# A change to a kernel

A Trainium2 kernel in raw Bass. Each change is traced through the code before it is run; then its result is given, and at the end why.

## The inputs

From the reference program:

~~~python
D_MODEL = 1024
BATCH = 1
SEQ = 256
DEPTH = 2
GRID_W = 64
CTX_LEN = 256
HEAD_DIM = 64
ROPE_THETA = 10000.0
NORM_EPS = 1e-6
Q_BLOCK = 128
A_HEADS = 8
A_KV_HEADS = 2
A_Q_W = A_HEADS * HEAD_DIM
A_KV_W = A_KV_HEADS * HEAD_DIM
B_HEADS = 8
B_Q_LORA = 384
B_KV_LORA = 256
B_NOPE = 64
B_ROPE = 32
B_V = 64
C_HEADS = 8
C_W = C_HEADS * HEAD_DIM
C_DECAY_LORA = 64
C_AAA_LORA = 64
C_GATE_LORA = 128
C_GN_EPS = 64e-5
D_HEADS = 8
D_W = D_HEADS * HEAD_DIM
NA_ROWS = 8
NA_COLS = 16
N_BRANCH = 4
BRANCH_W = 512
D_FF = 4 * D_MODEL
A_IN = A_Q_W + 2 * A_KV_W
B_IN = B_Q_LORA + B_KV_LORA + B_ROPE
C_IN = 3 * C_W + 2 * C_DECAY_LORA + 2 * C_AAA_LORA + C_GATE_LORA
D_IN = 3 * D_W
GATE_IN = N_BRANCH * D_MODEL
N_IN = A_IN + B_IN + C_IN + D_IN + GATE_IN
kernel_name = 'hybrid_prefix_flow_block'
~~~

The reference program's inputs, by name, type and shape:

~~~text
x: float32 [1, 256, 1024]
c: float32 [1, 1024]
ctx: float32 [1, 256, 1024]
c_ctx: float32 [1024]
w_ada: float32 [2, 1024, 6144]
b_ada: float32 [2, 6144]
g_norm1: float32 [2, 1024]
g_norm2: float32 [2, 1024]
w_in: float32 [2, 1024, 8992]
a_q_gain: float32 [2, 64]
a_k_gain: float32 [2, 64]
b_q_gain: float32 [2, 384]
b_kv_gain: float32 [2, 256]
b_w_q_up: float32 [2, 384, 768]
b_w_kv_up: float32 [2, 256, 1024]
c_mu: float32 [2, 1920]
c_w0: float32 [2, 2, 512]
c_w_decay: float32 [2, 2, 64, 512]
c_a0: float32 [2, 2, 512]
c_w_aaa: float32 [2, 2, 64, 512]
c_w_gate: float32 [2, 128, 512]
c_k_k: float32 [2, 512]
c_k_a: float32 [2, 512]
c_r_k: float32 [2, 8, 64]
c_gn_w: float32 [2, 512]
c_gn_b: float32 [2, 512]
d_rel_bias: float32 [2, 8, 15, 31]
w_branch: float32 [2, 4, 512, 1024]
w_out: float32 [2, 1024, 1024]
w_mlp1: float32 [2, 1024, 4096]
w_mlp2: float32 [2, 4096, 1024]
g_final: float32 [1024]
~~~

## The kernel

This version passes the check below. Parts that the changes do not touch are left out, as marked.

~~~python
import numpy as np
from contextlib import ExitStack
import concourse.bass as bass
from concourse import mybir
P = 128
D_MODEL, DEPTH = 1024, 2
CTX, SEQ = 256, 256
T = CTX + SEQ
KT = D_MODEL // P
D_FF = 4 * D_MODEL
HEADS, HD = 8, 64
PAIRS = HEADS // 2
B_QL, B_KVL, B_NOPE, B_ROPE = 384, 256, 64, 32
B_QD = B_NOPE + B_ROPE
# ... lines 15 to 28 left out
N_MERGE, N_OUT, N_UP, N_DOWN = 48, 8, 32, 32
N_PANELS = N_ADA + N_C + N_A + N_B + N_D + N_MERGE + N_OUT + N_UP + N_DOWN
P_ADA, P_C, P_A, P_B, P_D, P_MERGE, P_OUT, P_UP, P_DOWN = (
# ... lines 32 to 42 left out
G_ID, G_ONE, G_BLK, G_EPS = 0, P, 2 * P, 3 * P
# ... lines 44 to 157 left out
    tok = np.arange(SEQ)
    pos = (tok // GRID_W, tok % GRID_W)
    def rotary(base, width, perm, cos, sin):
        half = width // 4
# ... lines 162 to 177 left out
        before = (i < t_) if d == 0 else (i > t_)
        at = d * R_DIR
# ... lines 180 to 196 left out
class Stage:
    def __init__(self, name, steps, turns=None, **parts):
        self.name, self.steps, self.turns, self.parts, self.placed = name, steps, turns, parts, 0
def build(nc, x_t, c_cols, panels, vectors, small_b, small_c, bias_d, const_g, const_t, const_r, out_t):
# ... lines 201 to 211 left out
        def at(self, n):
            return self.base + n
    def sem(name, total=None):
        base = totals.get(name, 0)
        if total is not None:
            totals[name] = base + total
        return Sem(name, base if total is not None else 0)
    own = {}
    def link(e, instruction):
        step = own[id(e)]
        step[1] += 1
        instruction.then_inc(step[0], 1)
        e.wait_ge(step[0], step[1])
# ... lines 225 to 228 left out
        def take(self, e, n=None):
            n = self.filled if n is None else n
            self.filled = n + 1
            freed = self.free.at(max(n + 1 - len(self.banks), 0))
            if freed > 0:
                e.wait_ge(self.free.h, freed)
            return psum[:, self.banks[n % len(self.banks)], :]
        def arrived(self, e, n=None):
            n = self.emptied if n is None else n
            self.emptied = n + 1
            e.wait_ge(self.full.h, self.full.at(n + 1))
            return psum[:, self.banks[n % len(self.banks)], :]
# ... lines 241 to 253 left out
        def take(self, e, n):
            t = self.turn[n]
            if t >= 2:
                e.wait_ge(Turns.free[t % 2].h, t // 2)
            return psum[:, 6 + t % 2, :]
        def arrived(self, e, n):
            t = self.turn[n]
            e.wait_ge(Turns.full.h, t + 1)
            return psum[:, 6 + t % 2, :]
# ... lines 263 to 266 left out
    psum = ctx.enter_context(nc.psum_tensor("psum", [P, 8, 512], f32))
# ... lines 268 to 273 left out
    mod = sb("modulation", DEPTH * 48 * 2)[:, :].rearrange("p (l j s) -> p l j s", l=DEPTH, s=2)
# ... lines 275 to 279 left out
    norm_cols = sb("norm_cols", 8)
# ... lines 281 to 283 left out
    eps, gn_eps = gc[:, G_EPS:G_EPS + 1], gc[:, G_EPS + 1:G_EPS + 2]
# ... lines 285 to 297 left out
    def carver(at, end=None):
        pos = [at]
        def take(*shape):
            ap = carve(pos[0], *shape)
            n = 1
            for s in shape:
                n *= s
            pos[0] += n
            assert end is None or pos[0] <= end, (pos[0], end)
            return ap
        return take, pos
# ... lines 309 to 313 left out
        def take(self, l, at):
            n = len(self.order)
            self.order.append((l, at))
            return ring[:, n % SLOTS, :, :], panel_in[n % SLOTS], 16 * (n // SLOTS + 1)
    panel_in = [sem(f"panel_in_{s}") for s in range(SLOTS)]
    panels_begun = sem("panels_begun")
    early_in = [sem(f"early_in_{g}") for g in range(4)]
    early = carve(EARLY, 16, PANEL).rearrange("p n (k m) -> p n k m", k=KT)
    stream = Panels()
    def mm(out, lhsT, rhs, start, stop, check=False):
        return nc.tensor.matmul(out, lhsT, rhs, start=start, stop=stop, skip_group_check=check)
    def idle(n):
        for _ in range(n):
            yield
    def panel_fm(e, banks, l, at, src, tok, ready=None, n=None):
        ps = banks.take(e, n)
        w, slot_in, n_in = stream.take(l, at)
# ... lines 331 to 344 left out
        def wait(self, e, k):
            if k not in self.skipped:
                e.wait_ge(self.act.h, self.act.at(k + 1 - sum(t < k for t in self.skipped)))
            if k in self.tiles:
                e.wait_ge(self.dve.h, self.dve.at(self.tiles.index(k) + 1))
    def panel_tm(e, banks, l, at):
        ps = banks.take(e)
        w, slot_in, n_in = stream.take(l, at)
# ... lines 353 to 363 left out
    mod_ready = sem("mod_ready")
    def stage_start():
        silu_done, c_tanh, padded = sem("silu_done"), sem("c_tanh"), sem("c_padded")
        def pool(e):
            e.dma_start(csil[:, 0, :], c_cols).then_inc(c_in.h, 16)
            e.dma_start(gc[:, :], const_g).then_inc(small_in.h, 16)
            e.dma_start(vec[:, :, :], vectors.rearrange("l p n -> p l n")).then_inc(small_in.h, 16)
            nc.gpsimd.memset(csil_wide, 0.0).then_inc(padded.h, 1)
            yield
        def act(e):
            e.wait_ge(c_in.h, c_in.at(16))
            nc.scalar.activation(csil[:, 1, :], csil[:, 0, :], ACT.Tanh, scale=0.5).then_inc(c_tanh.h, 1)
            yield
# ... lines 377 to 392 left out
        def pe(e):
            e.wait_ge(silu_done.h, silu_done.at(1))
            e.wait_ge(small_in.h, small_in.at(32))
            yield
# ... lines 397 to 430 left out
        def act(e):
            for n, g in enumerate(groups):
                yield from idle(4 if late else 3)
                ps = rows.arrived(e, row_of(n))
                nc.scalar.activation(ada_rows[:, g % 2, :], ps[:, :P], ACT.Copy).then_inc(rows.freed(row_of(n)), 1)
                yield from idle(1 if late else 2)
# ... lines 437 to 458 left out
    def token_sums(bank, src, n, first):
        for tt in range(n // P):
            p = mm(psum[:, bank, 2 * tt:2 * tt + 2], src[:, tt * P:(tt + 1) * P], ones[:, 0:2], first and tt == 0, not first, check=True)
        return p
    def stage_squares(name, acc, bank, base):
        squared, added = sem(name + "_squared", KT), sem(name + "_added", KT - 2)
        def act(e):
            e.wait_ge(small_in.h, small_in.at(32))
            nc.scalar.activation(norm_cols[:, 0:1], eps, ACT.Sqrt)
            for k in range(KT):
                if k % 4 == 0:
                    e.wait_ge(x_in[k // 4].h, 16)
                nc.scalar.activation(h[:, k, :], x[:, k, :], ACT.Square).then_inc(squared.h, 1)
            yield
            yield
        def pe(e):
            yield
            e.wait_ge(added.h, added.at(KT - 2))
            token_sums(bank, acc, T, True)
            e.wait_ge(squared.h, squared.at(KT))
            token_sums(bank, h[:, KT - 1, :], T, False).then_inc(base.h, 1)
            yield
        def dve(e):
            for k in range(1, KT - 1):
                e.wait_ge(squared.h, squared.at(k + 1))
                if k > 1:
                    e.wait_ge(added.h, added.at(k - 1))
                nc.vector.tensor_tensor(acc, h[:, 0, :] if k == 1 else acc, h[:, k, :], ALU.add).then_inc(added.h, 1)
            yield
            yield
        return Stage(name, 2, pe=pe, act=act, dve=dve)
    def stage_scale(name, l, tok, bank, sums_full, final=False, share=None):
# ... lines 491 to 494 left out
        def act(e):
            e.wait_ge(sums_full.h, sums_full.at(1))
            nc.scalar.activation(cols, psum[:, bank, :2 * n // P], ACT.Sqrt, bias=eps, scale=1.0 / D_MODEL).then_inc(rooted.h, 1)
            yield
            yield
        def pe(e):
            yield
            e.wait_ge(inverted.h, inverted.at(1))
            for tt in range(n // P):
                p = mm(psum[:, bank, tt * P:(tt + 1) * P], norm_cols[:, 2 * tt:2 * tt + 1].broadcast_to([P, P]), ident, True, True)
            p.then_inc(spread_out.h, 1)
            yield
        def dve(e):
# ... lines 508 to 511 left out
            for k in range(KT):
# ... lines 513 to 517 left out
                if share and k in share[0].tiles:
                    ready, of, which = share
# ... lines 520 to 539 left out
    def stage_attention(kind, l, q_of, k_of, v_of, out, bias, prob, probT, begin):
# ... lines 541 to 550 left out
        def pe(e):
            for s in range(n_items + 3):
                if s < n_items:
                    g, qt = items[s]
                    t, half, nk = groups[g]
# ... lines 556 to 561 left out
                if s >= 3 and (s - 3) % 2 == 1:
                    n = s - 3
                    g = items[n][0]
                    t, half, nk = groups[g]
# ... lines 566 to 583 left out
        def dve(e):
            for s in range(n_items + 3):
                if s < n_items:
                    g, qt = items[s]
                    t, half, nk = groups[g]
# ... lines 589 to 605 left out
                if s >= 3 and (s - 3) % 2 == 1:
                    g = items[s - 3][0]
                    t, half, nk = groups[g]
# ... lines 609 to 636 left out
    def stage_a(l, at, ready, loadable, turned):
# ... lines 638 to 642 left out
        proj, sums, rots, vb = (Banks("a_" + n, b, t) for n, b, t in
                                (("proj", [0, 1, 2], 5), ("sums", [3], 5), ("rots", [4], 5), ("values", [5], 1)))
        squared, normed, rotated = sem("a_squared", 5), sem("a_normed", 5), sem("a_rotated", 5)
        def pool(e):
            e.wait_ge(loadable[0].h, loadable[0].at(loadable[1]))
            e.dma_start(consts, const_t).then_inc(consts_t_in.h, 16)
            yield from idle(50)
# ... lines 650 to 716 left out
    def stage_b(l, at, loadable):
# ... lines 718 to 727 left out
        ups = (("nope", 0), ("rope", 0), ("nope", 1), ("turn", 0), ("rope", 1), ("nope", 2), ("turn", 1), ("nope", 3))
        taken = {u: 11 + n for n, u in enumerate(ups)}
        groups = ((0, 3, B_QL, "b_q", nq), (3, 2, B_KVL, "b_kv", T))
        squared, normed, rotated, k_filled, added, inverted = (sem("b_" + n, t) for n, t in (
            ("squared", 5), ("normed", 5), ("rotated", 3), ("k_filled", 1), ("added", 1), ("inverted", 2)))
        width = [nq] * 3 + [T] * 3
        def pool(e):
            e.wait_ge(loadable[0].h, loadable[0].at(loadable[1]))
            e.dma_start(small, small_b[l]).then_inc(small_b_in.h, 16)
            yield from idle(15)
            e.wait_ge(squared.h, squared.at(2))
            nc.gpsimd.tensor_tensor(sq[:, 0, :nq], sq[:, 0, :nq], sq[:, 1, :nq], ALU.add).then_inc(added.h, 1)
            yield from idle(39)
            e.wait_ge(rotated.h, rotated.at(1))
            for hd in range(8):
                p = nc.gpsimd.tensor_copy(k[64:96, hd, :], kr[64:96, :])
            p.then_inc(k_filled.h, 1)
            yield from idle(15)
        def pe(e):
            def sums(g):
# ... lines 748 to 810 left out
        def act(e):
            def root(g):
                _, _, wide, _, nw = groups[g]
# ... lines 814 to 865 left out
        def dve(e):
# ... lines 867 to 870 left out
            def normalise(g):
                j0, n, _, gain, nw = groups[g]
# ... lines 873 to 897 left out
            for kind, j in ups:
                if kind == "turn":
# ... lines 900 to 902 left out
                    for i in range(4):
                        part = slice(32 * i, 32 * i + 32)
# ... lines 905 to 920 left out
        def pool(e):
            e.wait_ge(up_done[0].h, up_done[0].at(up_done[1]))
            e.dma_start(bias, bias_d[l].rearrange("a p h k -> p a h k")).then_inc(bias_in.h, 16)
            yield from idle(96)
        def pe(e):
            for j in range(8):
                yield from panel_fm(e, b, l, P_D + j, h, qw if j < 4 else full_row)
            for j in range(4):
                yield from panel_tm(e, b, l, P_D + 8 + j)
        def act(e):
            e.wait_ge(a_done[0].h, a_done[0].at(a_done[1]))
            for j in range(12):
                yield from idle(7)
                ps = b.arrived(e)
                if j < 4:
                    nc.scalar.activation(q[:, j, :], ps[:, :nq], ACT.Copy, scale=HD ** -0.5).then_inc(b.free.h, 1)
                elif j < 8:
                    nc.scalar.activation(k[:, j - 4, :], ps, ACT.Copy).then_inc(b.free.h, 1)
                else:
                    nc.scalar.activation(v[:, :, j - 8, :], ps.rearrange("p (a b) -> p a b", a=4), ACT.Copy).then_inc(b.free.h, 1)
                yield
# ... lines 942 to 946 left out
    def stage_branch(l, i, tok, src, y, gate, part, src_ready=None):
        n = tok.stop - tok.start
        place = MERGE_ORDER.index(i)
# ... lines 950 to 953 left out
        def pe(e):
            for mp in range(KT // 2):
                for g in range(2):
                    yield from panel_fm(e, turns, l, P_MERGE + 12 * place + 3 * mp + g, h, tok, n=gate_of(2 * mp + g))
                w, slot_in, n_in = stream.take(l, P_MERGE + 12 * place + 3 * mp + 2)
# ... lines 959 to 970 left out
        def act(e):
            for mp in range(KT // 2):
                for g in range(2):
                    yield from idle(7)
                    m = 2 * mp + g
                    ps = turns.arrived(e, gate_of(m))
                    if m >= 2:
                        turns.wait_freed(e, prod_of(m - 2))
                    nc.scalar.activation(gate[:, g, :n], ps[:, :n], ACT.Tanh, scale=0.5).then_inc(turns.freed(gate_of(m)), 1)
                    yield
                yield from idle(8)
# ... lines 982 to 1001 left out
    def stage_c(l, at, panels_of, v_read=None, loadable=None):
        pad, kept_part = at["c_pad"], at["c_kept"]
        first = n_mixed[0]
# ... lines 1005 to 1010 left out
        two = lambda a: a.rearrange("p (s t) -> p s t", s=2)
        def pool(e):
            if lora:
                e.wait_ge(loadable[0].h, loadable[0].at(loadable[1]))
                e.dma_start(at["c_small"], small_c[l]).then_inc(rwkv_in.h, 16)
                e.dma_start(at["c_consts"], const_r).then_inc(rwkv_in.h, 16)
                nc.gpsimd.memset(pad.rearrange("p a s t -> p (a s t)"), 0.0).then_inc(borders.h, 1)
            yield from idle(steps)
        def pe(e):
            for n, (j, _) in enumerate(panels_of):
                yield from panel_fm(e, turns, l, P_C + j, h, mid if lat_only(j) else full_row, n=n)
            yield from idle(2 * lora)
# ... lines 1023 to 1070 left out
    def stage_pair(l, ft, at, z, lora, n_z, lora_ready, attended=None):
# ... lines 1072 to 1100 left out
        half = (slice(0, 64), slice(64, 128))
# ... lines 1102 to 1104 left out
        both = lambda a: a.unsqueeze(1).broadcast_to([P, 2, T])
# ... lines 1106 to 1173 left out
        def prep_act(e):
# ... lines 1175 to 1184 left out
            nc.scalar.activation(norms[0], psum[:, 3, 0:8], ACT.Sqrt).then_inc(s_root.h, 1)
# ... lines 1186 to 1208 left out
        def prep_dve(e):
# ... lines 1210 to 1235 left out
            nc.vector.tensor_tensor(dl_i[:, 4:7, 1], mid_d[:, 1, 7:4:-1], mid_d[:, 1, 6:3:-1], ALU.add).then_inc(s_dl.h, 1)
            yield
            nc.vector.tensor_tensor(L3, L3, mid_d.unsqueeze(3).broadcast_to([P, 2, NCH, CHUNK]), ALU.subtract).then_inc(s_mid.h, 1)
# ... lines 1239 to 1265 left out
            nc.vector.tensor_tensor(kssum, ka[:, 0, :], ka[:, 1, :], ALU.add).then_inc(s_kak.h, 1)
# ... lines 1267 to 1405 left out
        def core_act(e):
# ... lines 1407 to 1421 left out
            for j in range(1, LEVELS):
                bb = 2 if j % 2 else 0
                e.wait_ge(b_full.h, b_full.at(j))
                nc.scalar.activation(B[:, :, :T // 2], psum[:, bb:bb + 2, :T // 2], ACT.Copy).then_inc(b_copied.h, 1)
# ... lines 1426 to 1438 left out
            for n in range(2):
                e.wait_ge(pu_full.h, pu_full.at(n + 1))
                nc.scalar.activation(flat4(pu[:, 0, 4 * n:4 * n + 4]), psum[:, 2 * n, :], ACT.Copy)
                nc.scalar.activation(flat4(pu[half[1], 1, 4 * n:4 * n + 4]), psum[half[0], 2 * n + 1, :], ACT.Copy).then_inc(pu_copied.h, 1)
# ... lines 1443 to 1460 left out
        def core_dve(e):
# ... lines 1462 to 1496 left out
            for n in range(2):
                e.wait_ge(pu_full.h, pu_full.at(n + 1))
                nc.vector.tensor_copy(flat4(pu[half[0], 1, 4 * n:4 * n + 4]), psum[half[1], 2 * n + 1, :]).then_inc(pu_crossed.h, 1)
            yield
            pieces = lambda n: psum[:, 2 * n:2 * n + 2, :].rearrange("p d (c a t) -> p d c a t", c=4, a=2)
            for n in range(2):
                e.wait_ge(gq_full.h, gq_full.at(n + 1))
                part = slice(4 * n, 4 * n + 4)
# ... lines 1505 to 1525 left out
        core = Stage(f"core{l}{ft}", RAW + LEVEL_STEPS + JOIN + SCAN, pe=core_pe, act=core_act, dve=core_dve, pool=core_pool)
# ... lines 1527 to 1543 left out
        def close_act(e):
            e.wait_ge(y_full.h, y_full.at(1))
            nc.scalar.activation(y, psum[:, 4, rows], ACT.Copy).then_inc(y_copied.h, 1)
# ... lines 1547 to 1549 left out
            nc.scalar.activation(sq[:, :n_y], y, ACT.Square).then_inc(s_ysq.h, 1)
            yield
            e.wait_ge(s_var.h, s_var.at(1))
            nc.scalar.activation(norms[1][:, :n_y // CHUNK], psum[:, 4, 0:n_y // CHUNK], ACT.Sqrt, bias=gn_eps, scale=1.0 / HD).then_inc(s_std.h, 1)
            yield
            yield from idle(CLOSE - 4)
        def close_dve(e):
            e.wait_ge(y_copied.h, y_copied.at(1))
            nc.vector.tensor_tensor(y, y, psum[:, 5, rows], ALU.add).then_inc(y_sum.h, 1)
            yield
            e.wait_ge(s_mean.h, s_mean.at(1))
            nc.vector.scalar_tensor_tensor(y, psum[:, 4, :n_y], -1.0 / HD, y, ALU.mult, ALU.add).then_inc(s_cent.h, 1)
# ... lines 1562 to 1581 left out
    def residual(e, outs, m, l, scale, tok, done):
# ... lines 1583 to 1587 left out
        p.then_inc(outs.free.h, 1)
    def stage_out(l, tok, y, summed, reloaded, scanned, acc):
        n = tok.stop - tok.start
        outs = Banks("outs", [4, 5], KT)
        squared, added, sums_full = sem("out_squared", KT), sem("out_added", KT - 2), sem("norm_sums", 1)
        def sum_up(e):
            e.wait_ge(added.h, added.at(KT - 2))
            token_sums(6, acc[:, :n], n, True)
            e.wait_ge(squared.h, squared.at(KT))
            token_sums(6, h[:, KT - 1, tok], n, False).then_inc(sums_full.h, 1)
        def add(e, k):
            e.wait_ge(squared.h, squared.at(k + 1))
            if k > 1:
                e.wait_ge(added.h, added.at(k - 1))
            nc.vector.tensor_tensor(acc[:, :n], h[:, 0, tok] if k == 1 else acc[:, :n], h[:, k, tok], ALU.add).then_inc(added.h, 1)
        def pool(e):
            if reloaded is not None:
                e.wait_ge(scanned.h, scanned.at(1))
                e.dma_start(x, x_t.rearrange("(k p) t -> p k t", p=P)).then_inc(reloaded.h, 16)
            yield from idle(8 * KT + 1)
        def pe(e):
            for m in range(KT):
                ps = outs.take(e)
                w, slot_in, n_in = stream.take(l, P_OUT + m)
                e.wait_ge(slot_in.h, n_in)
                for k in range(KT):
# ... lines 1614 to 1616 left out
                    if k == 0:
                        p.then_inc(panels_begun.h, 1)
                    if k == KT - 1:
                        p.then_inc(outs.full.h, 1)
# ... lines 1621 to 1623 left out
        def act(e):
            nc.scalar.activation(norm_cols[:, 0:1], eps, ACT.Sqrt)
            for m in range(KT):
                yield from idle(7)
                e.wait_ge(outs.free.h, outs.free.at(m + 1))
                nc.scalar.activation(h[:, m, tok], x[:, m, tok], ACT.Square).then_inc(squared.h, 1)
                yield
            yield
        def dve(e):
            if reloaded is not None:
                e.wait_ge(reloaded.h, 16)
            e.wait_ge(mod_ready.h, mod_ready.at(4 * l + 2))
            for m in range(KT):
                yield from idle(7)
                if m >= 2:
                    add(e, m - 1)
                residual(e, outs, m, l, lambda m, s: half_gate[:, l, m, s:s + 1], tok, None)
                yield
            yield
# ... lines 1643 to 1650 stand in the diff
            e.wait_ge(squared.h, squared.at(KT))
            token_sums(6, h[:, KT - 1, tok], n, False).then_inc(sums_full.h, 1)
        def add(e, k):
            e.wait_ge(squared.h, squared.at(k + 1))
            if k > 1:
                e.wait_ge(added.h, added.at(k - 1))
            nc.vector.tensor_tensor(acc[:, :n], h[:, 0, tok] if k == 1 else acc[:, :n], h[:, k, tok], ALU.add).then_inc(added.h, 1)
        def pe(e):
            for j in range(N_UP):
                yield from panel_fm(e, ups, l, P_UP + j, h, tok, ready if j == 0 else None)
            for m in range(KT):
                ps = outs.take(e)
                for q in range(4):
                    w, slot_in, n_in = stream.take(l, P_DOWN + 4 * m + q)
                    e.wait_ge(slot_in.h, n_in)
                    for k in range(KT):
                        if m == 0:
                            e.wait_ge(hid_ready.h, hid_ready.at(8 * q + k + 1))
                        p = mm(ps[:, :n], w[:, k, :], hid[:, 8 * q + k, :n], q == 0 and k == 0, q == 3 and k == 7)
                        if k == 0:
                            p.then_inc(panels_begun.h, 1)
                p.then_inc(outs.full.h, 1)
# ... lines 1673 to 1675 left out
        def act(e):
            for j in range(N_UP):
                yield from idle(7)
                ps = ups.arrived(e)
                if j >= 2:
                    e.wait_ge(hid_ready.h, hid_ready.at(j - 1))
                nc.scalar.activation(relu[:, j % 2, :n], ps[:, :n], ACT.Relu).then_inc(ups.free.h, 1)
                yield
            for m in range(KT):
                e.wait_ge(outs.free.h, outs.free.at(m + 1))
                nc.scalar.activation(h[:, m, tok], x[:, m, tok], ACT.Square).then_inc(squared.h, 1)
                yield
            yield
        def dve(e):
            for j in range(N_UP):
                yield from idle(7)
                e.wait_ge(ups.free.h, ups.free.at(j + 1))
                r = relu[:, j % 2, :n]
                nc.vector.tensor_tensor(hid[:, j, :n], r, r, ALU.mult).then_inc(hid_ready.h, 1)
                yield
            e.wait_ge(mod_ready.h, mod_ready.at(4 * l + 4))
            for m in range(KT):
                if m >= 2:
                    add(e, m - 1)
                residual(e, outs, m, l, lambda m, s: mod[:, l, 40 + m, s:s + 1], tok, None)
# ... lines 1701 to 1706 stand in the diff
        if stage.turns is not None:
            for step in range(stage.placed, stage.placed + n):
                stage.turns.passed(step)
        stage.placed += n
        if n:
            plan.append((stage, n))
        return n
    def barrier():
        plan.append((None, 0))
    def fill(atoms, n):
        while n > 0 and atoms:
            done = place(atoms[0][0], min(n, atoms[0][1]))
# ... lines 1719 to 1728 left out
    def layout(l):
        ow = T if l < DEPTH - 1 else SEQ
        at = {}
        take, pos = carver(KT * T)
# ... lines 1733 to 1736 left out
        take, pos = carver(one)
# ... lines 1738 to 1742 left out
        if l < DEPTH - 1:
            early, _ = carver(0, KT * T)
            lora, _ = carver(KT * T, KT * T + 12 * T)
            side, _ = carver(KT * T + 20 * T, KT * T + 28 * T)
            late, _ = carver(0, KT * T)
            at["d_q"], at["d_k"] = late(4, T), late(4, T)
            at["d_v"] = carve(KT * T + 20 * T, 4, 4, P)
        else:
            start = pos[0]
            early, pos = carver(start)
            lora, _ = carver(KT * T, KT * T + KT * ow + 4 * ow)
            side = early
            late, _ = carver(start)
# ... lines 1756 to 1760 left out
        late_lora = lora if l < DEPTH - 1 else early
# ... lines 1762 to 1767 left out
        if l < DEPTH - 1:
            places = [(0, KT * T, ("p_bk", "p_ar0")), (KT * T + KT * ow + 4 * ow, one, ("p_ar1",)),
                      (one, ARENA, [n for n in names if n not in ("p_bk", "p_ar0", "p_ar1")])]
        else:
            b_k, prob, t_consts = one + 8192, one + N_SB + 8 * ow + 8 * T + 4 * 512, start - N_TC - 2 * SEQ
            late_end = start + 4 * ow + 4 * T + 4 * 512
            places = [(one, b_k, ("p_bk", "p_ar0", "p_ar1", "p_X", "p_kk", "p_rs")),
                      (b_k, prob, ("c_rkv", "c_pad", "p_cols", "p_nrm")),
                      (prob, t_consts, ("p_m13", "p_vt", "p_bm", "p_kt")),
                      (t_consts, start, ("c_small",)),
                      (start, late_end, ("p_kssum", "p_lw", "p_Le")),
                      (late_end, ARENA, ("c_consts", "c_lora", "c_kept"))]
        for begin, end, group in places:
            take, _ = carver(begin, end)
# ... lines 1782 to 1788 stand in the diff
    rstd0 = carve(KT * T, T)
    place(stage_start())
    squares = stage_squares("x", rstd0, 0, start_sums)
    first = stage_ada(0, range(0, 4), ROW3, TURN3)
    place(squares, 1)
    place(first, 5)
    place(squares)
    stage, scaled = stage_scale("norm1_0", 0, full_row, 0, start_sums)
    place(stage, 1)
    place(first, 5)
    place(stage)
    place(first)
    ready = Ready("norm", (), ())
    stage = stage_modulate("norm1_0", 0, 0, full_row, scaled, ready)
    place(stage)
    loadable = (mod_ready, 1)
    def layer(l, ready, loadable, behind):
        tok = full_row if l < DEPTH - 1 else mid
        at = layout(l)
        off = tok.start
        stage, begin_a = stage_a(l, at, ready, loadable, [s.parts["turned"] for s in behind])
# ... lines 1810 to 1814 left out
        for _ in range(2):
# ... lines 1816 to 1818 left out
        att, a_done, _ = stage_attention("A", l, lambda t, i, qt: at["a_q"][64 * i:64 * i + 64, t, qt * P - off:(qt + 1) * P - off],
# ... lines 1820 to 1822 left out
        rest = [whole(b_stage)]
        weave(att, rest, [2 if l < DEPTH - 1 else 3] * att.steps)
        fill(rest, 1000)
        att, b_done, _ = stage_attention("B", l, lambda t, i, qt: at["b_q"][:B_QD, 2 * t + i, qt * P - off:(qt + 1) * P - off],
# ... lines 1827 to 1830 left out
        rest = [whole(d_stage)]
        weave(att, rest, [5] * att.steps)
        fill(rest, 1000)
        att, _, d_done = stage_attention("D", l, lambda t, i, qt: at["d_q"][64 * i:64 * i + 64, t, qt * P - off:(qt + 1) * P - off],
# ... lines 1835 to 1840 left out
        merge, _ = stage_branch(l, 0, tok, at["o_a"], at["y"], at["gate"], at["part"])
        lora_stage, _, lora_ready = stage_c(l, at, lora_panels, loadable=b_done)
        first_stage, n_z, _ = stage_c(l, at, panels_of(0))
        if l < DEPTH - 1:
            rest = [whole(merge)]
            weave(att, rest, [5] * att.steps)
            fill(rest, 1000)
            barrier()
            place(lora_stage)
            place(first_stage)
            attended = None
        else:
            rest = [whole(lora_stage), whole(first_stage)]
            weave(att, rest, [5] * att.steps)
            fill(rest, 1000)
            attended = d_done
        pairs, projected = [], [None]
        for p in range(PAIRS):
            if p:
                stage, n_z, _ = stage_c(l, at, panels_of(p), pairs[p - 2][4] if p > 1 else None)
# ... lines 1861 to 1867 stand in the diff
            for mp in range(KT // 2):
                for n in range(3):
# ... lines 1870 to 1876 stand in the diff
        if group:
            others.append([group.pop(), 1])
        others.insert(0, whole(projected[1]))
        weave(pairs[0][0], others, [2 if l < DEPTH - 1 else 3] * PREP)
        assert projected[1].placed == projected[1].steps
        total = sum(n for _, n in others) + 8 * 6
        given = 0
        for p in range(PAIRS):
            prep, core, close = pairs[p][:3]
            share = total * (p + 1) // PAIRS - given
            given += share
            if 0 < p < PAIRS - 1:
                others.insert(1 if others[0][1] < 8 else 0, whole(projected[p + 1]))
            for tick, n in enumerate(spread(share, CORE_FILL)):
# ... lines 1891 to 1893 left out
                if p < PAIRS - 1 and tick > RAW + LEVEL_STEPS:
                    while projected[p + 1].placed < projected[p + 1].steps:
                        fill(others, 1)
                    place(pairs[p + 1][0], 1 if tick == RAW + LEVEL_STEPS + 1 else 2)
                fill(others, n)
        scanned, closed = pairs[-1][3], pairs[-1][5]
        stage, summed = stage_branch(l, 2, tok, at["o_c"], at["y"], at["gate"], at["part"], closed)
        others.append([stage, 16])
        weave(pairs[-1][2], others, [2] * CLOSE)
        fill(others, 1000)
        place(stage)
        stage, sums = stage_out(l, tok, at["y"], summed, x_again if l == 0 else None, scanned, at["rstd"])
# ... lines 1906 to 1912 stand in the diff
        place(norm)
        for stage in behind:
# ... lines 1915 to 1930 stand in the diff
            place(norm)
            place(behind[0], 3)
            norm = stage_modulate("norm1_1", 1, 0, full_row, scaled, ready)
        else:
            behind = []
            norm, ready = stage_scale("final", l, tok, 6, sums, final=True)
        place(norm)
        return ready, loadable, behind
    behind = []
    for l in range(DEPTH):
        ready, loadable, behind = layer(l, ready, loadable, behind)
    stage_end = sem("stage_end")
    ENGINES = 4
    n_barriers = sum(s is None for s, _ in plan)
    def run(eng, key):
        own[id(eng)] = [sem(key + "_steps").h, 0]
        programs, ended, n_end = {}, {}, 0
        for stage, n in plan:
            if stage is None:
# ... lines 1950 to 1960 left out
    with ctx, nc.Block() as block:
        @block.tensor
        def _(eng):
            run(eng, "pe")
        @block.scalar
        def _(eng):
            run(eng, "act")
        @block.vector
        def _(eng):
            run(eng, "dve")
        @block.gpsimd
        def _(eng):
            run(eng, "pool")
        @block.sync
        def _(eng):
# ... lines 1976 to 1979 left out
            for n, (l, i) in enumerate(stream.order):
                slot = n % SLOTS
                if n >= SLOTS:
                    eng.wait_ge(panels_begun.h, n - SLOTS + 2)
                eng.dma_start(ring[:, slot, :, :], panels[l, i].rearrange("p (k m) -> p k m", k=KT)).then_inc(panel_in[slot].h, 16)
            for k in range(KT):
                eng.wait_ge(ready.h, ready.at(k + 1))
                eng.dma_start(out_t[k * P:(k + 1) * P, :], h[:, k, mid]).then_inc(sem("stored").h, 16)
            eng.wait_ge(sem("stored").h, 16 * KT)
# ... lines 1989 to 2012 left out
~~~

## The check

Each version is built for the chip and then run in the instruction-level simulator with its race detector on. The run must end, and the outputs must be finite and agree with the reference within bounds. A version can fail by a data race, a semaphore race, a deadlock, NaN or inf, wrong values, a read of memory that it has not written, or a refusal by the build. The simulator fills memory that was never written with NaN and refuses most reads of bytes that still belong to an earlier tile. The race detector takes semaphore waits and drains, with what follows from them, as order. Queue order serves between TensorE's matmuls and transposes, except in the row-tile case below; on another engine it does not order a compute instruction's write after an earlier compute instruction's read, whatever the distance. It also counts as data races, when nothing orders them, two engines on one PSUM bank and 32-partition quadrant, reads included; two matmuls from different row tiles of one tiling mode into one bank and quadrant; and two Pool instructions in which different Q7 cores both read or both write the same 16 partitions, the cores being counted from each operand's start partition. A wait on an engine's compute instruction covers its earlier compute instructions. Most reads of SBUF or PSUM bytes last written under another tensor's name are refused, padding included.

## Change 1, to the kernel above

~~~diff
--- before.py
+++ after.py
@@ -1643,8 +1643,8 @@
         return Stage(f"out{l}", 8 * KT + 1, pe=pe, act=act, dve=dve, pool=pool), sums_full
     def stage_mlp(l, tok, hid, relu, ready, acc):
         n = tok.stop - tok.start
-        ups, outs = Banks("mlp_ups", [0, 1, 2], N_UP), Banks("mlp_outs", [4, 5], KT)
-        hid_ready, squared, added, sums_full = sem("mlp_hidden", N_UP), sem("mlp_squared", KT), sem("mlp_added", KT - 2), sem("norm_sums", 1)
+        ups, outs = Banks("mlp_ups", [0, 1, 2], N_UP), Banks("outs", [4, 5], KT)
+        hid_ready, squared, added, sums_full = sem("mlp_hidden", N_UP), sem("out_squared", KT), sem("out_added", KT - 2), sem("norm_sums", 1)
         def sum_up(e):
             e.wait_ge(added.h, added.at(KT - 2))
             token_sums(6, acc[:, :n], n, True)
@@ -1701,6 +1701,231 @@
                 yield
             yield
         return Stage(f"mlp{l}", 8 * N_UP + KT + 1, pe=pe, act=act, dve=dve), sums_full, (outs.full, KT)
+    def stage_mlp7(l, tok, at, ready, closed):
+        n = tok.stop - tok.start
+        half = n // 2
+        left, right = slice(tok.start, tok.start + half), slice(tok.start + half, tok.stop)
+        hid, hx, wx, cx, acc = (at[a] for a in ("hid7", "hx", "wx", "cx", "rstd"))
+        NU, ND = N_UP // 2, KT // 2
+        inputs, weights, m1_done, hid_ready = (sem("mlp7_" + a, t) for a, t in (
+            ("inputs", 5), ("weights", 10 * NU), ("m1_done", 2 * NU), ("hidden", NU)))
+        m3_full, m4_full, m6_full, m3_copied, m67_copied, emptied = (sem("mlp7_" + a, NU + ND) for a in (
+            "m3_full", "m4_full", "m6_full", "m3_copied", "m67_copied", "emptied"))
+        residual_done, squared, added, sums_full = sem("mlp7_residual", ND), sem("out_squared", KT), sem("out_added", KT - 2), sem("norm_sums", 1)
+        loaded = {}
+        tile_of = lambda u: (u // 4, u % 4)
+        acc_of = lambda u: u if u < NU else NU + (u - NU) // 4
+        opens = lambda u: u < NU or u % 4 == 0
+        closes = lambda u: u < NU or u % 4 == 3
+        last_of = lambda v: v if v < NU else NU + 4 * (v - NU) + 3
+        def bank(v, b):
+            return psum[:, 3 * (v % 2) + b, :2 * half]
+        def quarters(v):
+            return psum[:, 3 * (v % 2):3 * (v % 2) + 2, :2 * half].rearrange("p b (a t) -> p b a t", a=2)
+        def m1_bank(v):
+            return psum[:, 6, 256 * (v % 2):256 * (v % 2) + half]
+        def pe(e):
+            def load(u):
+                q, r = tile_of(u)
+                first, second = (P_UP + 8 * q + r, P_UP + 8 * q + 4 + r) if u < NU else \
+                    (P_DOWN + 8 * (q - 4) + r, P_DOWN + 8 * (q - 4) + 4 + r)
+                loaded[u] = (stream.take(l, first), stream.take(l, second))
+            def right_side(u, part):
+                if u >= NU:
+                    return lambda k: hid[:, 4 * (u % 4) + k, part, :]
+                return (lambda k: h[:, k, left], lambda k: h[:, k, right], lambda k: h[:, 4 + k, left], lambda k: h[:, 4 + k, right],
+                        lambda k: hx[:, 0, k, :], lambda k: hx[:, 1, k, :], lambda k: hx[:, 2, k, :])[part]
+            def product(u, out, lhs, part, opening, ready_of=None, begins=False):
+                rhs = right_side(u, part)
+                for k in range(4):
+                    if ready_of is not None:
+                        ready_of(k)
+                    p = mm(out, lhs(k), rhs(k), opening and k == 0, closes(u) and k == 3, check=True)
+                    if begins and k == 0:
+                        p.then_inc(panels_begun.h, 1)
+                return p
+            def m2(u):
+                v, w = acc_of(u), wx[:, u % 2, 1]
+                ready_of = None
+                if u == 0:
+                    ready_of = lambda k: ready.wait(e, k)
+                elif v == NU:
+                    ready_of = lambda k: e.wait_ge(hid_ready.h, hid_ready.at(4 * (u % 4) + k + 1))
+                product(u, bank(v, 0)[:, half:], lambda k: w[:, k, :], 0, opens(u), ready_of)
+            def m5(u):
+                v, w = acc_of(u), wx[:, u % 2, 2]
+                ready_of = (lambda k: ready.wait(e, 4 + k)) if u == 0 else None
+                product(u, bank(v, 1)[:, :half], lambda k: w[:, k, :], 3, opens(u), ready_of)
+            def rest(u, at_weights):
+                v = acc_of(u)
+                (w1, _, _), (w2, _, _) = loaded[u]
+                e.wait_ge(weights.h, weights.at(at_weights))
+                if u == 0:
+                    e.wait_ge(inputs.h, inputs.at(3))
+                p = product(u, bank(v, 0)[:, :half], lambda k: w1[:, k, :], 1, False, begins=True)
+                if closes(u):
+                    p.then_inc(m3_full.h, 1)
+                yield
+                product(u, bank(v, 2)[:, :half], lambda k: w1[:, 4 + k, :], 6, opens(u))
+                yield
+                e.wait_ge(weights.h, weights.at(at_weights + 2))
+                if u == 0:
+                    e.wait_ge(inputs.h, inputs.at(4))
+                p = product(u, bank(v, 1)[:, half:], lambda k: w2[:, 4 + k, :], 2, False, begins=True)
+                if closes(u):
+                    p.then_inc(m4_full.h, 1)
+                yield
+                p = product(u, bank(v, 2)[:, half:], lambda k: w2[:, k, :], 5, False)
+                if closes(u):
+                    p.then_inc(m6_full.h, 1)
+                yield
+                if u == 0:
+                    e.wait_ge(inputs.h, inputs.at(5))
+                product(u, m1_bank(v), lambda k: wx[:, u % 2, 0, k, :], 4, opens(u)).then_inc(m1_done.h, 1)
+                yield
+            for u in range(2):
+                load(u)
+            for u in range(2):
+                e.wait_ge(weights.h, weights.at(1 + u))
+                m2(u)
+                yield
+            for u in range(2):
+                e.wait_ge(weights.h, weights.at(3 + u))
+                m5(u)
+                yield
+            for u in range(2):
+                yield from rest(u, 5 + 3 * u)
+            for u in range(2, 2 * NU):
+                load(u)
+                if opens(u):
+                    e.wait_ge(emptied.h, emptied.at(acc_of(u) - 1))
+                e.wait_ge(weights.h, weights.at(5 * u + 1))
+                m2(u)
+                yield
+                e.wait_ge(weights.h, weights.at(5 * u + 2))
+                m5(u)
+                yield
+                yield from rest(u, 5 * u + 3)
+            e.wait_ge(added.h, added.at(KT - 2))
+            token_sums(6, acc[:, :n], n, True)
+            e.wait_ge(squared.h, squared.at(KT))
+            token_sums(6, h[:, KT - 1, tok], n, False).then_inc(sums_full.h, 1)
+            yield
+        def pool(e):
+            def parts(u):
+                (w1, _, _), (w2, _, _) = loaded[u]
+                return w1[:, 0:4, :], w1[:, 4:8, :], w2[:, 0:4, :], w2[:, 4:8, :], wx[:, u % 2]
+            def arrived(u):
+                for _, slot_in, n_in in loaded[u]:
+                    e.wait_ge(slot_in.h, n_in)
+            def sum_2(u):
+                a11, a12, a21, a22, w = parts(u)
+                nc.gpsimd.tensor_tensor(w[:, 1], a21, a22, ALU.add).then_inc(weights.h, 1)
+            def sum_5(u):
+                a11, a12, a21, a22, w = parts(u)
+                nc.gpsimd.tensor_tensor(w[:, 2], a11, a12, ALU.add).then_inc(weights.h, 1)
+            def others(u):
+                a11, a12, a21, a22, w = parts(u)
+                nc.gpsimd.tensor_tensor(a12, a12, a22, ALU.subtract).then_inc(weights.h, 1)
+                nc.gpsimd.tensor_tensor(a21, a21, a11, ALU.subtract).then_inc(weights.h, 1)
+                nc.gpsimd.tensor_tensor(w[:, 0], a11, a22, ALU.add).then_inc(weights.h, 1)
+            e.wait_ge(closed.h, closed.at(1))
+            for u in range(2):
+                arrived(u)
+                sum_2(u)
+            for u in range(2):
+                sum_5(u)
+            for u in range(2):
+                others(u)
+            for u in range(2, 2 * NU):
+                arrived(u)
+                e.wait_ge(m1_done.h, m1_done.at(u - 1))
+                sum_2(u)
+                sum_5(u)
+                others(u)
+            yield from idle(14 * NU + 1)
+        def target(v):
+            c = hid[:, v, 0:4, :] if v < NU else cx[:, (v - NU) % 2, 0:4, :]
+            spare = hid[:, v, 4:6, :] if v < NU else cx[:, (v - NU) % 2, 4:6, :]
+            return c, spare
+        def act(e):
+            nc.scalar.activation(norm_cols[:, 0:1], eps, ACT.Sqrt)
+            for u in range(2 * NU):
+                yield from idle(6)
+                v = acc_of(u)
+                if closes(u):
+                    c, spare = target(v)
+                    e.wait_ge(m3_full.h, m3_full.at(v + 1))
+                    nc.scalar.activation(spare.rearrange("p a t -> p (a t)"), bank(v, 0), ACT.Copy).then_inc(m3_copied.h, 1)
+                    e.wait_ge(m6_full.h, m6_full.at(v + 1))
+                    nc.scalar.activation(c[:, ::3, :], bank(v, 2).rearrange("p (a t) -> p a t", a=2), ACT.Copy).then_inc(m67_copied.h, 1)
+                    if v >= NU:
+                        e.wait_ge(residual_done.h, residual_done.at(v - NU + 1))
+                        for m in (2 * (v - NU), 2 * (v - NU) + 1):
+                            nc.scalar.activation(h[:, m, tok], x[:, m, tok], ACT.Square).then_inc(squared.h, 1)
+                yield
+            yield
+        def dve(e):
+            def emptying(v):
+                c, spare = target(v)
+                e.wait_ge(m3_copied.h, m3_copied.at(v + 1))
+                e.wait_ge(m4_full.h, m4_full.at(v + 1))
+                nc.vector.tensor_tensor(c[:, 1:3, :], spare, bank(v, 1).rearrange("p (a t) -> p a t", a=2), ALU.add)
+                e.wait_ge(m67_copied.h, m67_copied.at(v + 1))
+                four = quarters(v)
+                outer = c[:, ::3, :]
+                m43 = four.rearrange("p b a t -> p (b a) t")[:, 3::-3, :]
+                m52 = four.rearrange("p b a t -> p (b a) t")[:, 2:0:-1, :]
+                link(e, nc.vector.tensor_tensor(outer, outer, m43, ALU.add))
+                link(e, nc.vector.tensor_tensor(outer, outer, m52, ALU.subtract))
+                e.wait_ge(m1_done.h, m1_done.at(last_of(v) + 1))
+                nc.vector.tensor_tensor(outer, outer, m1_bank(v).unsqueeze(1).broadcast_to([P, 2, half]), ALU.add).then_inc(emptied.h, 1)
+                e.wait_ge(emptied.h, emptied.at(v + 1))
+            b11, b12, b21, b22 = h[:, 0:4, left], h[:, 0:4, right], h[:, 4:8, left], h[:, 4:8, right]
+            for k in range(4):
+                ready.wait(e, k)
+            nc.vector.tensor_tensor(hx[:, 1], b11, b12, ALU.add).then_inc(inputs.h, 1)
+            for k in range(4, 8):
+                ready.wait(e, k)
+            nc.vector.tensor_tensor(hx[:, 2], b21, b22, ALU.add).then_inc(inputs.h, 1)
+            e.wait_ge(inputs.h, inputs.at(2))
+            nc.vector.tensor_tensor(b12, b12, b22, ALU.subtract).then_inc(inputs.h, 1)
+            nc.vector.tensor_tensor(b21, b21, b11, ALU.subtract).then_inc(inputs.h, 1)
+            nc.vector.tensor_tensor(hx[:, 0], b11, b22, ALU.add).then_inc(inputs.h, 1)
+            for u in range(NU):
+                yield from idle(6)
+                emptying(u)
+                s = hid[:, u]
+                flat = s[:, 0:4, :].rearrange("p a t -> p (a t)")
+                link(e, nc.vector.scalar_tensor_tensor(flat, flat, 0.0, flat, ALU.max, ALU.mult))
+                two = s[:, 0:4, :].rearrange("p (a b) t -> p a b t", a=2)
+                nc.vector.tensor_tensor(s[:, 5:7, :], two[:, :, 0, :], two[:, :, 1, :], ALU.add)
+                link(e, nc.vector.tensor_tensor(s[:, 4, :], s[:, 0, :], s[:, 3, :], ALU.add))
+                nc.vector.tensor_tensor(s[:, 1:3, :], s[:, 1:3, :], s[:, 3::-3, :], ALU.subtract).then_inc(hid_ready.h, 1)
+                yield
+            e.wait_ge(mod_ready.h, mod_ready.at(4 * l + 4))
+            def residual_of(m, s, c):
+                return nc.vector.scalar_tensor_tensor(x[:, m, (left, right)[s]], c, mod[:, l, 40 + m, s:s + 1], x[:, m, (left, right)[s]],
+                                                      ALU.mult, ALU.add)
+            def add(k):
+                e.wait_ge(squared.h, squared.at(k + 1))
+                if k > 1:
+                    e.wait_ge(added.h, added.at(k - 1))
+                nc.vector.tensor_tensor(acc[:, :n], h[:, 0, tok] if k == 1 else acc[:, :n], h[:, k, tok], ALU.add).then_inc(added.h, 1)
+            for mp in range(ND):
+                yield from idle(27)
+                emptying(NU + mp)
+                c = cx[:, mp % 2]
+                residual_of(2 * mp, 0, c[:, 0, :])
+                residual_of(2 * mp, 1, c[:, 1, :])
+                residual_of(2 * mp + 1, 0, c[:, 2, :])
+                residual_of(2 * mp + 1, 1, c[:, 3, :]).then_inc(residual_done.h, 1)
+                for k in (2 * mp, 2 * mp + 1):
+                    if 0 < k < KT - 1:
+                        add(k)
+                yield
+            yield
+        return Stage(f"mlp{l}", 14 * NU + 1, pe=pe, act=act, dve=dve, pool=pool), sums_full, (residual_done, ND)
     plan = []
     def place(stage, steps=None):
         n = stage.steps - stage.placed if steps is None else min(steps, stage.steps - stage.placed)
@@ -1782,7 +2007,13 @@
             for n in group:
                 at[n] = take(*names[n])
         take, _ = carver(one)
-        at["hid"], at["relu"], at["rstd"] = take(32, ow), take(2, ow), take(T)
+        if l < DEPTH - 1:
+            take, _ = carver(KT * T)
+            at["hid7"], at["hx"], at["wx"] = take(16, 7, ow // 2), take(3, 4, ow // 2), take(2, 3, 4, P)
+            at["rstd"] = take(T)
+            at["cx"] = at["hx"].rearrange("p a k t -> p (a k t)").rearrange("p (b a t) -> p b a t", b=2, a=6)
+        else:
+            at["hid"], at["relu"], at["rstd"] = take(32, ow), take(2, ow), take(T)
         return at
     ROW3, TURN3 = ("row3", [7, 6]), ("turn3", [3])
     start_sums, x_again = sem("norm_sums", 1), sem("x_again")
@@ -1861,7 +2092,7 @@
                 projected.append(stage)
             r, k, v = rkv(p)
             pairs.append(stage_pair(l, p, at, (r, k, v), at["c_lora"], n_z, lora_ready, attended if p == 0 else None))
-        modulation = [[a, g] for a, g in [(0, g) for g in range(4, 12)] + [(1, g) for g in range(8)]] if l == 0 else []
+        modulation = [[a, g] for a, g in [(0, g) for g in range(4, 12)] + [(1, g) for g in range(9)]] if l == 0 else []
         others, group = [], []
         for i in (1, 3) if l < DEPTH - 1 else (0, 1, 3):
             stage = stage_branch(l, i, tok, at["o_" + "abcd"[i]], at["y"], at["gate"], at["part"])[0] if i else merge
@@ -1870,7 +2101,7 @@
                     others.append([stage, 8])
                     if group:
                         others.append([group.pop(), 1])
-                    if modulation and n:
+                    if modulation and (n or len(others) == 1):
                         a, g = modulation.pop(0)
                         group.append(stage_ada(a, [g]))
                         others.append([group[0], 4])
@@ -1906,7 +2137,7 @@
         place(stage)
         def late_group(g, bank):
             return stage_ada(1, [g], (f"row_{bank}", [bank]), (f"turn_{bank}", [bank]), late=True)
-        behind = [late_group(8 if l == 0 else 11, 7)]
+        behind = [late_group(9 if l == 0 else 11, 7)]
         place(behind[0], 1)
         ready = Ready("norm", (0, 3, 6) if l == 0 else (3, 6), () if l == 0 else (3, 6))
         norm, scaled = stage_scale(f"norm2_{l}", l, tok, 6, sums, share=(ready, l, 1))
@@ -1915,16 +2146,17 @@
             place(stage, 4 - stage.placed)
         norm = stage_modulate(f"norm2_{l}", l, 1, tok, scaled, ready)
         place(norm)
-        stage, sums, loadable = stage_mlp(l, tok, at["hid"], at["relu"], ready, at["rstd"])
-        place(stage, 12)
+        if l == 0:
+            stage, sums, loadable = stage_mlp7(l, tok, at, ready, closed)
+            place(stage, 14)
+        else:
+            stage, sums, loadable = stage_mlp(l, tok, at["hid"], at["relu"], ready, at["rstd"])
+            place(stage, 12)
         for late in behind:
             place(late)
-        if l == 0:
-            place(stage, 12)
-            place(late_group(9, 3))
         place(stage)
         if l == 0:
-            behind = [late_group(10, 3)]
+            behind = [late_group(10, 7)]
             place(behind[0], 1)
             ready = Ready("norm", (0, 3, 6), ())
             norm, scaled = stage_scale("norm1_1", 1, full_row, 6, sums, share=(ready, 1, 0))
~~~

### Trace

1. The hunks, in order.
- `stage_mlp`: bank and semaphore names become "outs", "out_squared" and "out_added", sharing bases with `stage_out`.
- `stage_mlp7` is new. It uses PSUM banks 0 to 5 for six products and bank 6 for the seventh, `hid7`, `hx`, `wx`, `cx`, `rstd`, ring slots rewritten by Pool, and the "mlp7_" semaphores.
- `layout`: for layer 0 the buffers `hid7` (16,7,256), `hx` (3,4,256), `wx` (2,3,4,128), `rstd` and `cx` (alias of `hx`) start at `KT * T`.
- `modulation`: `range(8)` becomes `range(9)`, and one slot condition is loosened.
- Late ada groups: 8 becomes 9 on bank 7, the group 9 call on bank 3 goes, and group 10 moves to bank 7.
- The layer calls `stage_mlp7` when `l == 0`, placing 14 steps first.

2. Semaphore names. `sem(name, total)` takes the running total as base and adds to it, so each reuse of "out_squared" starts at the earlier stage's final count. In layer 0, `stage_out` adds 8 squares, then `mlp7` adds 8. Sole producers remain ACT for squared and DVE for added. This closes at `totals[name] = base + total`.

3. Algebra. Pool names w1 = (a11, a12) and w2 = (a21, a22). The banks receive:
- bank 0: left `a11*(b12-b22)` = M3, right `(a21+a22)*b11` = M2.
- bank 1: left `(a11+a12)*b22` = M5, right `a22*(b21-b11)` = M4.
- bank 2: left `(a12-a22)*(b21+b22)` = M7, right `(a21-a11)*(b11+b12)` = M6.

`c[:, 1:3]` = (M3+M5, M2+M4). The outer pair starts as (M7, M6), adds `3::-3` = (M4, M3), subtracts `2:0:-1` = (M5, M2) and adds M1 to both. All four blocks are right. `flat, 0.0, flat, ALU.max, ALU.mult` gives max(x,0)*x, which is relu squared. `s[:, 5:7]` = (s0+s1, s2+s3), `s[:, 4]` = s0+s3, and `s[:, 1:3]` becomes (s1-s3, s2-s0), as `right_side` expects. Values hold.

4. Written-bits. Does a second half in one bank lose its partner's sum? In bank 0, m2 opens with start on the right, and M3 on the left has `opening` False. Its bits were cleared by m2's start, so it overwrites. For v = 16, u = 16 opens and u = 17 to 19 pass False everywhere, so they accumulate. In bank 6 a start at v+1 clears the bits of v's half, but v has closed by then; data stays. The Trainium skill's PSUM page says that only bits are cleared. Closed.

5. Weight counts. The order for u = 0 and 1 is sum_2 (1, 2), sum_5 (3, 4), others(0) (5, 6, 7), others(1) (8, 9, 10). `rest(0, 5)` waits 5 and 7; `rest(1, 8)` waits 8 and 10. For u = 2, sum_2 is 11, sum_5 is 12 and others is 13 to 15; PE waits 11, 12, 13, 15. The last, u = 31, ends at 160 = 10*16. Slot release: w1's reuse needs the start of w2's M4, which waits for count 5u+5, so Pool has finished reading a11. Closed.

6. Pool in-place updates. For u = 2 the instructions include:
`nc.gpsimd.tensor_tensor(w[:, 1], a21, a22, ALU.add)` reads a21.
`nc.gpsimd.tensor_tensor(w[:, 2], a11, a12, ALU.add)` reads a12.
`nc.gpsimd.tensor_tensor(a12, a12, a22, ALU.subtract)` writes a12.
`nc.gpsimd.tensor_tensor(a21, a21, a11, ALU.subtract)` writes a21.
Is anything between the read of a12 and its write? Pool's waits are `arrived(u)` and `m1_done`, both before sum_2. Between sum_5 and others there is none; each instruction only increments `weights`, and Pool never waits on `weights`. For u = 0 the sequence is sum_5(0), sum_5(1), others(0), again without a wait.
The check states that on an engine other than TensorE, queue order does not order a write after an earlier read, whatever the distance. So the write of a12 is unordered with sum_5's read, and for u >= 2 the write of a21 with sum_2's read. Each core touches only its own 16 partitions here, but the stated rule makes no exception for that. DVE does the matching thing with a wait, `e.wait_ge(inputs.h, inputs.at(2))`, before overwriting b12. The suspicion stands: a data race on ring slots on every schedule.

7. Bank 6. M1(v) goes to `psum[:, 6, 256 * (v % 2):...]`, so both parities share one bank on all quadrants. DVE reads it in the last add of `emptying(v)` after `m1_done.at(last_of(v) + 1)`. What keeps PE off bank 6 meanwhile? For v = 0, M1 of u = 1 is issued after waits on weights 8 and 10 only. For u = 5, `emptied.at(acc_of(u) - 1)` = 4 covers v = 0 to 3, while DVE may still be reading M1(4). Pool's chain waits on `m1_done` and DMA arrivals, none of which depend on DVE's emptying. So PE's write to bank 6 is unordered with DVE's read of the other half. The check counts a shared bank and quadrant as a race, disjoint columns included; the Trainium skill's PSUM page says likewise. A second fault of the same kind.

8. Banks 0 to 5. ACT reads bank 0 of the set after `m3_full`, with M2 already complete. DVE reads bank 1 after `m4_full`, and reads bank 0 only after `m67_copied`, which covers ACT's earlier copy. PE reopens the set at v+2 after `emptied` reaches v+1. Closed.

9. `hx` and `cx`. Both hold 3072 elements. ACT first writes `cx` at v = 16 after `m3_full` 17, by when PE has passed its last `hx` read at u = 15. The reuse at v = 18 follows ACT's waits on `residual_done`. h is squared only after those, past the last read of h. Closed.

10. DVE in place. `emptying` ends with a wait on its own `emptied`, covering all before it. The flat product is linked, and `s[:, 1:3]` is overwritten after a link on `s[:, 4]`, which covers the sums that read it. Closed.

11. Layout. `hid7` to `rstd` ends at 4096 + 28672 + 3072 + 3072 + 512 = 39424 elements. `ARENA` and `one` are in lines left out, so fit and overlap with `y` are undecided. No refusal or cycle shows in the printed lines; late groups sit on bank 7, apart from the new banks.

12. Weighing. Pool's unwaited overwrite of a12, and of a21 for u >= 2, is certain on every schedule and is met first, near the start of the new stage. The bank 6 overlap of PE and DVE follows. The arithmetic is sound, so the forecast is a data race.

Verdict before the run: it fails with a data race (chance of passing: 4 in 100).

### Result

The version failed with a data race.

~~~text
PsumBankConflict: PSUM bank conflict (core 0): PE WRITE(psum) and the earlier DVE READ(psum) both use PSUM bank 6, partitions 0-31, and nothing orders them: the earlier instruction is DVE instruction #930 and engine PE is only synchronized with DVE instructions through #926.
Prior Instruction I-17523 : DVE TensorTensor wait:S[mlp7_m1_done]>=1 out=[dt.float32@arena_set+4096:[[41288, 128], [768, 2], [1, 256]]] in=[dt.float32@arena_set+4096:[[41288, 128], [768, 2], [1, 256]], dt.float32@psum_set+3072:[[4096, 128], [0, 2], [1, 256]]] op=AluOpType.add  update:S[mlp7_emptied]++1
Current Instruction I-6624 :  PE Matmult out=[dt.float32@psum_set+3328:[[4096, 128], [1, 256]]] in=[dt.float32@arena_set+32768:[[41288, 128], [1, 256]], dt.float32@arena_set+37376:[[41288, 128], [1, 128]]] start_tensor_calc=True stop_tensor_calc=False tile_size=(128, 128) tile_position=(0, 0) 
~~~

## Trying a fix

Step 7: M1 of v = 1, at `psum_set+3328` in bank 6, meets DVE #930 reading M1(0) at +3072; PE knows DVE only through #926. PE must await `emptied` v before opening M1(v), bank 7 serving late groups. Step 6's unwaited Pool overwrites get a `weights` wait.

~~~diff
--- before.py
+++ after.py
@@ -1782,4 +1782,6 @@
                 if u == 0:
                     e.wait_ge(inputs.h, inputs.at(5))
+                if v > 0 and opens(u):
+                    e.wait_ge(emptied.h, emptied.at(v))
                 product(u, m1_bank(v), lambda k: wx[:, u % 2, 0, k, :], 4, opens(u)).then_inc(m1_done.h, 1)
                 yield
@@ -1827,4 +1829,5 @@
             def others(u):
                 a11, a12, a21, a22, w = parts(u)
+                e.wait_ge(weights.h, weights.at(max(4, 5 * u + 2)))
                 nc.gpsimd.tensor_tensor(a12, a12, a22, ALU.subtract).then_inc(weights.h, 1)
                 nc.gpsimd.tensor_tensor(a21, a21, a11, ALU.subtract).then_inc(weights.h, 1)
~~~

`emptied` v follows DVE's read of M1(v-1), whose products PE has already issued, so no cycle arises. Pool's counts are 4 for u = 0, 7 for u = 1 and 5u+2 after, all raised by instructions already issued. Later u only accumulate into their own group. The remaining risk is a fault hidden behind the early stop: layer 0's new layout, the late groups on bank 7, or rounding. Chance of passing: 77 in 100.

The patched version passed the check.

The run confirms that the patched version passes; it was not run on a chip. The `emptied` wait cures the bank 6 fault and gives up the overlap of M1 of v with DVE's emptying of v − 1. The Pool wait adds order that no run showed to be needed or tested alone. "Later u only accumulate into their own group" is false: u = 2 to 16, 20, 24 and 28 open groups, which the new wait covers.

## Why change 1 failed

The deciding rule is the check's: two engines on one PSUM bank and quadrant race, reads included, even in disjoint columns. Before the change, no printed line of `stage_mlp` shared a bank in this way: `Banks` gave whole banks, with `take` waiting on `free`. On a chip, by the PSUM page, such a TensorE write and VectorE read, when they overlap, raise `PSUM_COLLISION` and can return wrong data. No chip run is shown.

The trace in hindsight. The forecast of a data race was right, but it was ranked on a wrong cause; step 7 has the real pair. Step 12 is false in "is met first": M1 of u = 1 waits for weights 10, so Pool's overwrites for u = 0 and 1 came earlier in the run, yet bank 6 was reported. This also leaves step 6's "a data race on ring slots on every schedule" unsupported. Why the rule quoted there gave no report is not shown, and the patched version adds a wait there, so its pass does not test it. Step 5's "waits for count 5u+5" is false for u = 0, where `rest(0, 5)` waits for 7; its conclusion holds, since count 7 is the last of `others(0)`. Step 7's "none of which depend on DVE's emptying" is too broad: from u = 2 PE waits for an `emptied` count before it opens a product, so later `m1_done` counts follow some earlier emptying. None of them brings the emptying of v − 1 before M1 of v, so its conclusion holds. The pass settles step 11's doubt about fit and overlap.

To carry over. When two alternating accumulators share one PSUM bank and quadrant, even in different columns, check that each product's first matmul waits for the other engine's read of the previous product, including the first products issued before the main loop.
